# A change to a kernel

A Trainium2 kernel in raw Bass. Each change is traced through the code before it is run; then its result is given, and at the end why.

## The inputs

From the reference program:

~~~python
D_MODEL = 1024
BATCH = 1
SEQ = 1024
DEPTH = 1
CHUNK = 64
Q_BLOCK = 128
PLE_DIM = 256
D_FF = 4 * D_MODEL
EPS = 1e-6
GLA_HEADS = 4
GLA_DK = D_MODEL // 16
GLA_DV = D_MODEL // 8
GLA_GATE_RANK = 16
GLA_TAU = 16.0
GLA_WIDTH = GLA_HEADS * GLA_DV
MLA_HEADS = 8
MLA_NOPE = 64
MLA_ROPE = 32
MLA_V = 64
MLA_QK = MLA_NOPE + MLA_ROPE
MLA_Q_RANK = 256
MLA_KV_RANK = 128
MLA_WIDTH = MLA_HEADS * MLA_V
ROPE_THETA = 10000.0
D_MIX = GLA_WIDTH + MLA_WIDTH
IN_SPLITS = (GLA_HEADS * GLA_DK, GLA_HEADS * GLA_DK, GLA_WIDTH, GLA_GATE_RANK,
             GLA_WIDTH, MLA_Q_RANK, MLA_KV_RANK, MLA_ROPE)
D_IN = (GLA_HEADS * GLA_DK * 2 + GLA_WIDTH * 2 + GLA_GATE_RANK
        + MLA_Q_RANK + MLA_KV_RANK + MLA_ROPE)
CTX_LEN = 256
GRID_W = 64
N_MIXERS = 3
N_ATTN = (DEPTH + 2) // N_MIXERS
N_FNET = (DEPTH + 1) // N_MIXERS
N_RWKV = DEPTH // N_MIXERS
NORM_EPS = 1e-6
DA_HEADS = 8
DA_HEAD_DIM = D_MODEL // DA_HEADS // 2
ROPE_BASE = 10000.0
SUBLN_EPS = 1e-5
FN_GROUPS = 8
def setup_inputs(seed=0):
    out = dict(first_inputs(seed))
    for name, value in second_inputs(seed + 1).items():
        if name != "x":
            out[name + "_2"] = value
    return out
def setup_inputs(seed=0):
    import zlib
    import numpy as np
    out = dict(_drawn_inputs(seed))
    spreads = {}
    factors = {'gla_gate_b': 3.049,
     'mla_q_norm': 7.237,
     'mla_kv_norm': 3.843,
     'qk_norm_q': 6.832,
     'qk_norm_k': 6.745,
     'ple_norm': 4.795,
     'b_ple_gate': 4.874,
     'ctx_2': 8.0,
     'c_ctx_2': 7.507,
     'norm_gain_2': 8.0,
     'ada_b_2': 8.0,
     'final_gain_2': 7.722,
     'da_lam_q_2': 8.0,
     'da_lam_k_2': 8.0,
     'da_subln_gain_2': 22.15}
    for name, (base, spread) in spreads.items():
        noise = np.random.default_rng([zlib.crc32(name.encode()), seed]).standard_normal(out[name].shape)
        drawn = base * np.exp(spread * noise) if base else spread * noise
        out[name] = jnp.asarray(drawn.astype(out[name].dtype))
    for name, factor in factors.items():
        out[name] = (out[name] * factor).astype(out[name].dtype)
    return out
~~~

## The kernel

This version passes the check below. Parts that the changes do not touch are left out, as marked.

~~~python
from contextlib import ExitStack
import concourse.bass as bass
from concourse import mybir
F32 = mybir.dt.float32
F32R = mybir.dt.float32r
I32 = mybir.dt.int32
ALU = mybir.AluOpType
ACT = mybir.ActivationFunctionType
AX = mybir.AxisListType
P = 128
S = 1024
D = 1024
TT = S // P
# ... lines 14 to 19 left out
GH, GDK, GDV, GR = 4, 64, 128, 16
MH, MNOPE, MROPE, MV, MQK = 8, 64, 32, 64, 96
# ... lines 22 to 34 left out
class Chip:
# ... lines 36 to 38 left out
        self.Xhi, self.Xlo = Tiles(), Tiles()
        self.out_stored = nc.alloc_semaphore("out_stored")
    def sb(self, name, shape, dt=F32, ctx=None):
        return (ctx or self.ctx).enter_context(self.nc.sbuf_tensor(name, shape, dt))
# ... lines 43 to 46 left out
    def banks(self, name, ctx, n=8):
        return [ctx.enter_context(self.nc.psum_tensor(f"{name}{i}", [P, NCOL], F32)) for i in range(n)]
    def sem(self, name, ctx):
        s = self.nc.alloc_semaphore(name)
        self.used.append(s)
        return s
    def renew_semaphores(self):
        nc, used = self.nc, self.used
        with nc.Block() as block:
            @block.gpsimd
            def _(pool):
                numbers = sorted(s.num for s in used)
                at = 0
                for i in range(1, len(numbers) + 1):
                    if i == len(numbers) or numbers[i] != numbers[i - 1] + 1:
                        nc.gpsimd.sem_clear(range(numbers[at], numbers[i - 1] + 1))
                        at = i
# ... lines 64 to 92 left out
def half_parts(c, gain, bias=None, load=None):
# ... lines 94 to 96 left out
def norm_transpose(nc, chip, name, parts):
# ... lines 98 to 102 left out
    with ExitStack() as ctx:
# ... lines 104 to 109 left out
        banks = c.banks(f"{name}_ps", ctx)
        loaded = {t: c.sem(f"{name}_loaded{t}", ctx) for t in loads}
        ss_ready, mean_ready, rstd_ready, scaled_ready, turned, hi_ready, full_ready, lo_ready = (
# ... lines 113 to 119 left out
        def bank_of(n):
            h, k = divmod(n, KT)
            tile_list, gain, bias, out, at = parts[h]
# ... lines 123 to 129 left out
        def _(act):
# ... lines 131 to 135 left out
            for n in range(N):
                bank, k, cols, gain, bias, (hi, _) = bank_of(n)
                act.wait_ge(turned, n + 1)
                if bias is None:
                    nc.scalar.activation(hi[:, k, cols], bank, ACT.Copy, scale=gain[:, k:k + 1]).then_inc(hi_ready, 1)
                else:
                    nc.scalar.activation(hi[:, k, cols], bank, ACT.Identity, scale=gain[:, k:k + 1],
                                         bias=bias[:, k:k + 1]).then_inc(hi_ready, 1)
        @block.gpsimd
        def _(pool):
# ... lines 146 to 154 left out
            for n in range(N if full is not None else 0):
                bank, k, cols, _, _, (hi, lo) = bank_of(n)
                pool.wait_ge(full_ready, n + 1)
                nc.gpsimd.tensor_tensor(lo[:, k, cols], full[:, n % 3, 0:bank.shape[1]], hi[:, k, cols].bitcast(F32),
                                        ALU.subtract).then_inc(lo_ready, 1)
        @block.vector
        def _(dve):
            def shifted(n):
                bank, k, cols, gain, bias, _ = bank_of(n)
                dve.wait_ge(hi_ready, n + 1)
# ... lines 165 to 173 left out
            for h in range(len(parts)):
                for n in range(h * KT, (h + 1) * KT):
# ... lines 176 to 179 left out
                    dve.wait_ge(hi_ready, n + 1)
                    nc.vector.scalar_tensor_tensor(out=lo[:, k, cols], in0=bank, scalar=gain[:, k:k + 1],
                                                   in1=hi[:, k, cols].bitcast(F32), op0=ALU.mult,
                                                   op1=ALU.subtract).then_inc(lo_ready, 1)
# ... lines 184 to 195 left out
class Weights:
    def __init__(self, chip, name, ctx, groups, done=None):
# ... lines 198 to 203 left out
        self.hi_ready = c.sem(f"{name}_w_hi_ready", ctx)
# ... lines 205 to 212 left out
    def load_chunk(self, sp, n):
# ... lines 214 to 216 left out
        at = 0
        for piece in (ap if isinstance(ap, list) else [ap]):
            w = piece.shape[1]
            sp.dma_start(self.stage[:, n % SLOTS, at:at + w], piece).then_inc(self.loaded[n % SLOTS], 16)
# ... lines 221 to 227 left out
    def split_hi(self, act, n):
# ... lines 229 to 233 left out
        self.nc.scalar.activation(self.hi[:, g % 2, k, 0:w], self.stage[:, n % SLOTS, 0:w], ACT.Copy)\
            .then_inc(self.hi_ready, 1)
# ... lines 236 to 238 left out
    def split_lo_chunk(self, pool, n):
        g, k, _ = self.chunks[n]
        pool.wait_ge(self.hi_ready, n + 1)
# ... lines 242 to 260 left out
def project_and_prepare(nc, chip, a, d):
    c = chip
    GW = 256
    ZW = GR + MQR + MKVR + MROPE
# ... lines 265 to 286 left out
    with ExitStack() as ctx:
        sb = lambda n, s, dt=F32: c.sb("pp_" + n, s, dt, ctx=ctx)
        sem = lambda n: c.sem("pp_" + n, ctx)
        free = c.H[:].rearrange("p a n -> p (a n)")
        zc = free[:, 0:TT * ZW].rearrange("p (t n) -> p t n", t=TT)
        at = TT * ZW
# ... lines 293 to 340 left out
        roped, turned, hi_ready, lo_ready = sem("roped"), sem("turned"), sem("hi_ready"), sem("lo_ready")
# ... lines 342 to 365 left out
        def _(sp):
# ... lines 367 to 380 left out
            sp.dma_start(gq[:], a["qk_norm_q"].to_broadcast([P, MQK])).then_inc(loaded, 16)
            sp.dma_start(gk[:], a["qk_norm_k"].to_broadcast([P, MQK])).then_inc(loaded, 16)
            sp.dma_start(pos_i[:], a["positions"][0].rearrange("(t p) -> p t", p=P)).then_inc(loaded, 16)
            sp.dma_start(freq[:], a["inv_freq"].to_broadcast([P, 16])).then_inc(loaded, 16)
# ... lines 385 to 469 left out
        def _(act):
            def split_hi(g, k):
# ... lines 472 to 475 left out
                nc.scalar.activation(w_hi[:, k, columns(g)], raw, ACT.Copy).then_inc(w_hi_ready, 1)
            def split_up(n):
                act.wait_ge(u_loaded[n], 16)
                nc.scalar.activation(u_dst[n][0], w_f[:, n, 0:u_rows[n].shape[1]], ACT.Copy).then_inc(u_hi_ready, 1)
# ... lines 480 to 483 left out
            def take(n):
                g, o = outs[n]
                act.wait_ge(result_ready, n + 1)
                if g == 0:
                    nc.scalar.activation(zc[:, o, :], p_bank[n % 2][:, 0:ZW], ACT.Copy).then_inc(copied, 1)
# ... lines 489 to 498 left out
                nc.scalar.activation(held, bank, ACT.Silu if g >= 5 else ACT.Copy,
                                     scale=GDK ** -0.5 if g == 1 else 1.0).then_inc(copied, 1)
                if n > first_out[1]:
                    store(n - 1)
            def latents_high(t):
                act.wait_ge(loaded, 16 * 6)
                act.wait_ge(c_turned, t + 1)
                for j in range(3):
                    nc.scalar.activation(cT_hi[:, t % 2, j, :], c_bank[:, j * P:(j + 1) * P], ACT.Copy,
                                         scale=gc[:, j:j + 1]).then_inc(c_hi, 1)
# ... lines 509 to 522 left out
            def values_high(t):
                if t:
                    act.wait_ge(v_out, 32 * t)
                for g in range(2):
                    nc.scalar.activation(v_hi[:, 4 * g:4 * g + 4, :],
                                         up_bank[2 + g][:].rearrange("p (h n) -> p h n", h=4)[:, :, MNOPE:],
                                         ACT.Copy).then_inc(v_hi_ready, 1)
            def high(t, m):
# ... lines 531 to 534 left out
                nc.scalar.activation(qk_hi[:, q, 4 * g:4 * g + 4, :],
                                     turn_bank[0:MQK].rearrange("p (h n) -> p h n", h=4), ACT.Copy).then_inc(hi_ready, 1)
# ... lines 537 to 541 left out
            for s in range(STEPS):
# ... lines 543 to 547 left out
                if s < len(slots):
                    n, part = slots[s]
# ... lines 550 to 572 left out
        def _(dve):
# ... lines 574 to 586 left out
            def latents_low(t):
                dve.wait_ge(c_hi, 3 * t + 3)
                for j in range(3):
                    nc.vector.scalar_tensor_tensor(
                        out=cT_lo[:, t % 2, j, :], in0=c_bank[:, j * P:(j + 1) * P], scalar=gc[:, j:j + 1],
                        in1=cT_hi[:, t % 2, j, :].bitcast(F32), op0=ALU.mult, op1=ALU.subtract).then_inc(c_lo, 1)
# ... lines 593 to 648 left out
            def rope(t, q):
# ... lines 650 to 661 left out
                nc.vector.tensor_tensor(x1, rop[:, b, 0], rop[:, b, 1], ALU.subtract).then_inc(roped, 1)
                nc.vector.tensor_tensor(x2, rop[:, b, 2], rop[:, b, 3], ALU.add).then_inc(roped, 1)
            def low(t, m):
                q, g = divmod(m, 2)
                dve.wait_ge(hi_ready, 4 * t + m + 1)
                nc.vector.tensor_tensor(qk_lo[:, q, 4 * g:4 * g + 4, :],
                                        turn_bank[0:MQK].rearrange("p (h n) -> p h n", h=4),
                                        qk_hi[:, q, 4 * g:4 * g + 4, :].bitcast(F32), ALU.subtract).then_inc(lo_ready, 1)
# ... lines 670 to 697 left out
        def _(pe):
            def project(s):
                n, part = slots[s]
# ... lines 701 to 771 left out
def gated_linear_attention(nc, chip, a, d):
    c = chip
    CH = 4
    UT = CH * P
    UNITS = [(h, p) for h in range(TT // CH) for p in range(GH // 2)]
# ... lines 777 to 779 left out
    CHUNKS = len(UNITS) * CH
    BLOCKS = ([(0, 0, P, 0, P)] + [(1, at, 64, 0, 64) for at in range(0, P, 64)] +
              [(NQ - 1, at, 32, 0, 32) for at in range(0, P, 32)] + [(2, at, 16, 16, 16) for at in range(0, P, 32)])
    with ExitStack() as ctx:
        sb = lambda n, s, dt=F32: c.sb("gla_" + n, s, dt, ctx=ctx)
        sem = lambda n: c.sem("gla_" + n, ctx)
        qT, kT = sb("qT", [P, 2, S]), sb("kT", [P, 2, S])
        v = c.H[:, 0:TT // 2, :].rearrange("p a (b n) -> p (a b) n", n=GH * GDV)
        gate = c.H[:, TT // 2:TT, :].rearrange("p a (b n) -> p (a b) n", n=GH * GDV)
        glow = sb("glow", [P, TT, GR])
# ... lines 790 to 796 stand in the diff
        diff = sb("diff", [P, 2, UT])
        expo = sb("expo", [P, 2, UT])
        expn = sb("expn", [P, UT])
        qs = sb("qs", [P, 2, NQ + 1, UT])
        ks = sb("ks", [P, 2, NQ + 1, UT])
        dec = sb("dec", [P, 2, CH])
        state = sb("state", [P, 2, 2 * GDV])
        st = sb("st", [P, 4, P])
        kdt = sb("kdt", [P, 2, P])
        o_sq = sb("o_sq", [P, 2 * GDV])
        o_ss, o_ms, o_rs = sb("o_ss", [P, 2]), sb("o_ms", [P, 2]), sb("o_rs", [P, 2, 2])
        on = sb("on", [P, 2, CH, 2 * GDV])
        banks = c.banks("gla_ps", ctx)
        PIECES = 2 * (3 * D // NCOL)
# ... lines 811 to 816 left out
            sem(x) for x in ("cond_loaded", "cond_ready", "ada_w_used", "ada_row_ready"))
        ada_w_loaded = [sem(f"ada_w_loaded{i}") for i in range(4)]
        ada_b_loaded, ada_stored = [[sem(f"{x}{i}") for i in range(2)] for x in ("ada_b_loaded", "ada_stored")]
# ... lines 820 to 826 stand in the diff
        mag_ready, low_ready, ln_ready, b_ready = sem("mag_ready"), sem("low_ready"), sem("ln_ready"), sem("b_ready")
        diff_ready, exp_ready, q_used, k_used = sem("diff_ready"), sem("exp_ready"), sem("q_used"), sem("k_used")
        scored, st_ready, st_used = sem("scored"), sem("st_ready"), sem("st_used")
        kd_turned, kdt_ready, update_ready, state_ready = (
            sem("kd_turned"), sem("kdt_ready"), sem("update_ready"), sem("state_ready"))
        o_squared, o_summed, o_rstd, o_done = (
# ... lines 833 to 838 stand in the diff
            for place, src, s in (
                (glow[:], d["zc"].rearrange("t p n -> p t n"), loaded), (w2[:], a["gla_gate_w2"][0], loaded),
                (gb[:], a["gla_gate_b"][0].rearrange("(k p) -> p k", p=P), loaded),
                (qT[:, :, first], d["gqk"][0:2, :, first].rearrange("k p s -> p k s"), qk_loaded[0]),
# ... lines 843 to 849 stand in the diff
            ):
                sp.dma_start(place, src).then_inc(s, 16)
            sp.dma_start(cond_in[:, :, 0], a["c_2"][0].rearrange("(k p) -> p k", p=P)).then_inc(cond_loaded, 16)
# ... lines 853 to 856 left out
            for m in range(PIECES):
                g, half = divmod(m, 2)
                cols = slice(g * NCOL, (g + 1) * NCOL)
# ... lines 860 to 863 left out
                if half == 0:
                    if g >= 2:
                        store_row(g - 2)
                    sp.dma_start(ada_b[:, g % 2], a["ada_b_2"][:, cols].to_broadcast([2, NCOL]))\
                        .then_inc(ada_b_loaded[g % 2], 16)
            for g in (PIECES // 2 - 2, PIECES // 2 - 1):
                store_row(g)
            for i in range(2):
                sp.wait_ge(ada_stored[i], 16 * (PIECES // 4))
        @block.gpsimd
        def _(pool):
# ... lines 875 to 883 left out
            def prep(u, part):
                h, p = UNITS[u]
                kk = kT[:, p, h * UT:(h + 1) * UT]
                pool.wait_ge(qk_loaded[h], 32)
                if u >= 2 and part == 1:
                    pool.wait_ge(st_used, 2 * CH * (u - 1))
                for need, src, dst in ((), ((1, expo[:, 0], 0), (2, expo[:, 1], 1)), ((3, expo[:, 0], 2), (5, expn[:], 3)),
                                       ((7, expo[:, 1], 4),))[part]:
                    pool.wait_ge(exp_ready, 7 * u + need)
                    nc.gpsimd.tensor_tensor(ks[:, u % 2, dst], kk, src, ALU.mult).then_inc(k_used, 1)
            def chunk(n):
                pool.wait_ge(o_summed, n + 1)
                step(nc.gpsimd.tensor_scalar(o_ms[:], o_ss[:], 1.0 / GDV, EPS, ALU.mult, ALU.add))
                if n >= 2:
                    pool.wait_ge(o_done, n - 1)
# ... lines 899 to 913 stand in the diff
            act.wait_ge(gl_turned, 1)
            nc.scalar.activation(glowT[:, 0:NCOL], banks[0][0:GR, :], ACT.Copy).then_inc(gl_ready, 1)
            nc.scalar.activation(glowT[:, NCOL:S], banks[1][0:GR, :], ACT.Copy).then_inc(gl_ready, 1)
# ... lines 917 to 921 left out
            def prep(u, part):
                h, p = UNITS[u]
                if part == 0:
                    act.wait_ge(pre_ready, u + 1)
                    if u:
                        act.wait_ge(b_ready, u)
                    nc.scalar.activation(mag[:], banks[0][:], ACT.Abs, bias=gb[:, p:p + 1]).then_inc(mag_ready, 1)
                    act.wait_ge(mag_ready, u + 1)
                    step(nc.scalar.activation(mag[:], mag[:], ACT.Exp, scale=-1.0))
                    nc.scalar.activation(mag[:], mag[:], ACT.Ln, bias=1.0).then_inc(ln_ready, 1)
                def level(i):
                    act.wait_ge(diff_ready, 5 * u + i + 1)
                    if i == 2:
                        act.wait_ge(q_used, 5 * u + 1)
                        act.wait_ge(k_used, 5 * u + 1)
                    elif u:
                        act.wait_ge(q_used, 5 * u)
                        act.wait_ge(k_used, 5 * u)
                    step(nc.scalar.activation(diff[:, i % 2], diff[:, i % 2], ACT.Abs))
                    nc.scalar.activation(expo[:, i % 2], diff[:, i % 2], ACT.Exp, scale=-1.0 / TAU).then_inc(exp_ready, 1)
                if part == 1:
                    level(0)
                    level(1)
                if part == 2:
                    level(2)
                    act.wait_ge(diff_ready, 5 * u + 4)
                    act.wait_ge(q_used, 5 * u + 2)
                    act.wait_ge(k_used, 5 * u + 2)
                    nc.scalar.activation(expo[:, 1], diff[:, 1], ACT.Exp, scale=1.0 / TAU).then_inc(exp_ready, 1)
                    nc.scalar.activation(expn[:], diff[:, 1], ACT.Exp, scale=-1.0 / TAU).then_inc(exp_ready, 1)
                if part == 3:
                    act.wait_ge(q_used, 5 * u + 3)
                    act.wait_ge(k_used, 5 * u + 3)
                    nc.scalar.activation(expo[:, 0], b[:], ACT.Exp, scale=1.0 / TAU).then_inc(exp_ready, 1)
                    act.wait_ge(diff_ready, 5 * u + 5)
                    act.wait_ge(q_used, 5 * u + 4)
                    nc.scalar.activation(expo[:, 1], diff[:, 0], ACT.Exp, scale=1.0 / TAU).then_inc(exp_ready, 1)
            def keys(n):
                act.wait_ge(kd_turned, n + 1)
                if n >= 2:
                    act.wait_ge(update_ready, n - 1)
                nc.scalar.activation(kdt[:, n % 2], banks[5][:, 0:P], ACT.Copy).then_inc(kdt_ready, 1)
            def square(n):
                act.wait_ge(st_used, 2 * (n + 1))
                if n:
                    act.wait_ge(o_summed, n)
                nc.scalar.activation(o_sq[:], banks[3 + n % 2][:, 0:2 * GDV], ACT.Square).then_inc(o_squared, 1)
            def out(u):
# ... lines 970 to 979 stand in the diff
            def part(g):
                act.wait_ge(ada_w_used, 2 * (g + 1))
# ... lines 982 to 997 stand in the diff
        @block.vector
        def _(dve):
# ... lines 1000 to 1006 left out
            def difference(slot, block_len, ref, sign=1):
                bb = b[:].rearrange("p (n t) -> p n t", t=block_len)
                rr = bb[:, :, ref:ref + 1].to_broadcast([P, UT // block_len, block_len])
                o = diff[:, slot].rearrange("p (n t) -> p n t", t=block_len)
                return nc.vector.tensor_tensor(o, bb, rr, ALU.subtract) if sign > 0 else \
                    nc.vector.tensor_tensor(o, rr, bb, ALU.subtract)
            def prep(u, part):
                h, p = UNITS[u]
                qq = qT[:, p, h * UT:(h + 1) * UT]
                par = u % 2
                dve.wait_ge(qk_loaded[h], 32)
                def decayed(i, need, src):
                    dve.wait_ge(exp_ready, 7 * u + need)
                    nc.vector.tensor_tensor(qs[:, par, i], qq, src, ALU.mult).then_inc(q_used, 1)
                if part == 0:
                    dve.wait_ge(mag_ready, u + 1)
                    nc.vector.tensor_scalar(low[:], banks[0][:], gb[:, p:p + 1], 0.0, ALU.add, ALU.min)\
                        .then_inc(low_ready, 1)
                    dve.wait_ge(low_ready, u + 1)
                    dve.wait_ge(ln_ready, u + 1)
                    step(nc.vector.tensor_tensor(low[:], low[:], mag[:], ALU.subtract))
                    if u:
                        dve.wait_ge(exp_ready, 7 * u)
                    nc.vector.tensor_tensor_scan(b[:], reset[:], low[:], 0.0, ALU.mult, ALU.add).then_inc(b_ready, 1)
                    dve.wait_ge(b_ready, u + 1)
                    if u >= 2:
                        dve.wait_ge(st_used, 2 * CH * (u - 1))
                    difference(0, 2 * LEVELS[0], LEVELS[0] - 1).then_inc(diff_ready, 1)
                    difference(1, 2 * LEVELS[1], LEVELS[1] - 1).then_inc(diff_ready, 1)
                if part == 1:
                    decayed(0, 1, expo[:, 0])
                    difference(0, 2 * LEVELS[2], LEVELS[2] - 1).then_inc(diff_ready, 1)
                    decayed(1, 2, expo[:, 1])
                    step(difference(1, 16, 7))
                    nc.vector.tensor_scalar(diff[:, 1], diff[:, 1], 80.0 * TAU, -80.0 * TAU, ALU.min, ALU.max)\
                        .then_inc(diff_ready, 1)
                if part == 2:
                    decayed(2, 3, expo[:, 0])
                    difference(0, P, P - 1, -1).then_inc(diff_ready, 1)
                if part == 3:
                    decayed(3, 4, expo[:, 1])
                    dve.wait_ge(exp_ready, 7 * u + 6)
                    nc.vector.tensor_copy(dec[:, par], expo[:, 0].rearrange("p (c t) -> p c t", t=P)[:, :, P - 1])\
                        .then_inc(dve_step, 1)
                    steps[0] += 1
                    decayed(4, 6, expo[:, 0])
            def mask(n):
# ... lines 1054 to 1060 left out
            def advance(n):
                u, i = divmod(n, CH)
                h, p = UNITS[u]
                dve.wait_ge(update_ready, n + 1)
                dve.wait_ge(st_used, 2 * (n + 1))
                for hd in range(2):
                    rows, cols = slice(64 * hd, 64 * hd + 64), slice(GDV * hd, GDV * (hd + 1))
# ... lines 1068 to 1074 left out
                nc.vector.tensor_reduce(out=o_ss[:], in_=o_sq[:].rearrange("p (h n) -> p h n", h=2), op=ALU.add,
                                        axis=AX.X).then_inc(o_summed, 1)
            def finish(n):
# ... lines 1078 to 1084 stand in the diff
                for hd in range(2):
                    cols = slice(GDV * hd, GDV * (hd + 1))
                    last = nc.vector.scalar_tensor_tensor(
                        out=on[:, u % 2, i, cols], in0=banks[3 + n % 2][:, cols], scalar=o_rs[:, n % 2, hd:hd + 1],
                        in1=gate[:, t, (2 * p + hd) * GDV:(2 * p + hd + 1) * GDV], op0=ALU.mult, op1=ALU.mult)
                last.then_inc(o_done, 1)
            def out(u):
# ... lines 1092 to 1099 stand in the diff
                dve.wait_ge(ada_b_loaded[g % 2], 16 * (g // 2 + 1))
                if g >= 2:
                    dve.wait_ge(ada_stored[g % 2], 16 * (g // 2))
                nc.vector.tensor_tensor(ada_row[:, g % 2], banks[7][0:2, :], ada_b[:, g % 2], ALU.add)\
                    .then_inc(ada_row_ready, 1)
            nc.vector.tensor_reduce(out=pick[:], in_=c.ident[:].rearrange("p (j c) -> p c j", c=32)[:, 0:2, :], op=ALU.add,
                                    axis=AX.X).then_inc(pick_ready, 1)
            for i in range(CH):
# ... lines 1108 to 1124 stand in the diff
            out(len(UNITS) - 1)
        @block.tensor
        def _(pe):
# ... lines 1128 to 1133 left out
            def gates(u):
                h, p = UNITS[u]
                if u:
                    pe.wait_ge(low_ready, u)
                if u >= 3:
                    pe.wait_ge(lo_ready, 2 * (u - 2))
                nc.tensor.matmul(banks[0][:], w2[:, p * P:(p + 1) * P], glowT[:, h * UT:(h + 1) * UT],
                                 start=True, stop=True).then_inc(pre_ready, 1)
            def scores(n):
                u, i = divmod(n, CH)
                par = u % 2
                tok = slice(i * P, (i + 1) * P)
# ... lines 1146 to 1162 left out
            def outputs(n):
                u, i = divmod(n, CH)
                h, p = UNITS[u]
                t, par = h * CH + i, u % 2
                tok = slice(i * P, (i + 1) * P)
                vv = v[:, t, 2 * p * GDV:(2 * p + 2) * GDV]
                pe.wait_ge(kdt_ready, n + 1)
                if n:
                    pe.wait_ge(state_ready, n)
                nc.tensor.matmul(banks[6][:, 0:2 * GDV], kdt[:, n % 2], vv, start=True, stop=True)\
                    .then_inc(update_ready, 1)
                if n >= 2:
                    pe.wait_ge(o_done, n - 1)
                ob = banks[3 + n % 2]
                nc.tensor.matmul(ob[:, 0:2 * GDV], qs[:, par, NQ, tok], state[:, p], start=True, stop=True,
                                 skip_group_check=True)
                for hd in range(2):
                    m = 2 * n + hd
                    pe.wait_ge(st_ready, m + 1)
                    last = nc.tensor.matmul(ob[:, GDV * hd:GDV * (hd + 1)], st[:, m % 4],
                                            vv[:, GDV * hd:GDV * (hd + 1)], start=False, stop=True,
                                            skip_group_check=True)
                    last.then_inc(st_used, 1)
            def out(u):
                pe.wait_ge(o_done, (u + 1) * CH)
                ahead = min(u + 3, len(UNITS))
                pe.wait_ge(mag_ready, ahead)
                pe.wait_ge(low_ready, ahead)
                for hd in range(2):
                    if 2 * u + hd:
                        pe.wait_ge(lo_ready, 2 * u + hd)
                    for i in range(CH):
                        last = nc.tensor.transpose(banks[0][:, i * P:(i + 1) * P], on[:, u % 2, i, GDV * hd:GDV * (hd + 1)],
# ... lines 1196 to 1209 left out
            def modulate_sum(g):
                pe.wait_ge(pick_ready, 1)
# ... lines 1212 to 1229 stand in the diff
                    else:
# ... lines 1231 to 1236 stand in the diff
    HEADS_OUT = GH * GDV // P
    QT = S // P
# ... lines 1239 to 1241 left out
    KB = QT + 1
    CHUNKS = 3
# ... lines 1244 to 1255 left out
    def products(g):
        r = 2 * g % PER
        out = []
        for base, place, keys in ((W, 0, QT - r), (0, QT - r, r + 2)):
            for j in range(keys):
                skip = P if j == keys - 1 else 0
                for low in (False, True):
                    out.append((slice(base + skip, base + W), j, place + j, skip, low, j == 0 and not low))
        return out
    with ExitStack() as ctx:
        sb = lambda n, s, dt=F32: c.sb("ma_" + n, s, dt, ctx=ctx)
        sem = lambda n: c.sem("ma_" + n, ctx)
# ... lines 1268 to 1282 left out
        inv_ready, prob_ready, turned, hi_ready, lo_ready = (
            sem(x) for x in ("inv_ready", "prob_ready", "turned", "hi_ready", "lo_ready"))
# ... lines 1285 to 1298 left out
        def _(sp):
# ... lines 1300 to 1312 left out
            for i in range(2):
                for place, at in ((c.mod_bias[:, i], 0), (mod_scale[:, i], D)):
                    sp.dma_start(place, d["mod_row"][i, at:at + D].rearrange("(k p) -> p k", p=P)).then_inc(mod_loaded, 16)
            sp.wait_ge(x_loaded, 16)
        @block.gpsimd
        def _(pool):
            row = mask_f[MQK:MQK + 1]
            nc.gpsimd.memset(row, 0.0).then_inc(mask_ready, 1)
            pool.wait_ge(mask_ready, 1)
            nc.gpsimd.memset(row[:, 0, 0:64], 1e30).then_inc(mask_ready, 1)
            nc.gpsimd.memset(row[:, 1, 64:P], 1.0).then_inc(mask_ready, 1)
# ... lines 1324 to 1331 left out
            def low_out(g):
# ... lines 1333 to 1335 left out
                nc.gpsimd.tensor_tensor(place_of(c.Xlo, g), o_sum[x].rearrange("p (a n) -> p a n", n=W),
                                        place_of(c.Xhi, g).bitcast(F32), ALU.subtract).then_inc(o_lo, 1)
# ... lines 1338 to 1343 left out
        def _(pe):
            pe.wait_ge(mask_copied, 4)
            def score(u, z):
# ... lines 1347 to 1356 left out
                keys = blocks * P
# ... lines 1358 to 1380 left out
            def values(n):
# ... lines 1382 to 1384 left out
                if half == 0:
                    pe.wait_ge(lo_ready, CHUNKS * n)
# ... lines 1387 to 1416 left out
        def _(act):
# ... lines 1418 to 1423 left out
            def exp(u, z):
                _, blocks, first = parts(u)[z]
                act.wait_ge(low_score_ready, 2 * u + z + 1)
                if u >= BUF:
                    act.wait_ge(turned, CHUNKS * (u - BUF + 1))
# ... lines 1429 to 1431 left out
            def high(u, i):
# ... lines 1433 to 1437 left out
                nc.scalar.activation(pT_hi[:, u // 2 % 2, place:place + blocks, b * P:(b + 1) * P],
                                     turn_bank[m % 2][:, 0:blocks * P].rearrange("p (j q) -> p j q", q=P), ACT.Copy)\
                    .then_inc(hi_ready, 1)
            def copy_low(g):
# ... lines 1442 to 1444 left out
                nc.scalar.activation(o_low[:], o_bank[MV:2 * MV, :], ACT.Copy).then_inc(o_low_ready, 1)
# ... lines 1446 to 1464 left out
        def _(dve):
# ... lines 1466 to 1473 left out
            def low(u, i):
# ... lines 1475 to 1477 left out
                dve.wait_ge(hi_ready, m + 1)
                nc.vector.tensor_tensor(pT_lo[where],
                                        turn_bank[m % 2][:, 0:blocks * P].rearrange("p (j q) -> p j q", q=P),
                                        pT_hi[where].bitcast(F32), ALU.subtract).then_inc(lo_ready, 1)
# ... lines 1482 to 1504 left out
def project_into_residual(nc, chip, name, weights, gate=None):
    c = chip
    groups = [[weights[k * P:(k + 1) * P, n * NCOL:(n + 1) * NCOL] for k in range(KT)] for n in range(HALVES)]
    with ExitStack() as ctx:
# ... lines 1509 to 1513 left out
        gate_loaded = c.sem(f"{name}_gate_loaded", ctx)
        part = c.sb(f"{name}_part", [P, 2, NCOL], ctx=ctx) if gate is not None else None
        squares = c.sb(f"{name}_squares", [P, D], ctx=ctx)
        summed = c.sem(f"{name}_summed", ctx)
        banks = c.banks(f"{name}_ps", ctx)
# ... lines 1519 to 1521 left out
        def _(sp):
            if gate is not None:
                sp.dma_start(gate_sb[:], gate).then_inc(gate_loaded, 16)
# ... lines 1525 to 1549 left out
        def _(dve):
            if gate is not None:
                dve.wait_ge(gate_loaded, 16)
            for n, (g, t) in enumerate(outs):
# ... lines 1554 to 1556 left out
                if gate is not None:
                    nc.vector.tensor_tensor(part[:, n % 2], src, gate_sb[:, cols], ALU.mult).then_inc(gated, 1)
# ... lines 1559 to 1561 left out
def mlp(nc, chip, a):
# ... lines 1563 to 1565 left out
    with ExitStack() as ctx:
        sb = lambda n, s, dt=F32: c.sb("mlp_" + n, s, dt, ctx=ctx)
        sem = lambda n: c.sem("mlp_" + n, ctx)
# ... lines 1569 to 1581 left out
        def rows(n):
# ... lines 1583 to 1587 left out
            at = g * NCOL + j * P
# ... lines 1589 to 1596 left out
        def _(pool):
            for n in range(G * 2 * KT):
                which, k = divmod(n % (2 * KT), KT)
                pool.wait_ge(w_hi_ready, n + 1)
                nc.gpsimd.tensor_tensor(w_lo[:, which, k], stage[:, n % SLOTS], w_hi[:, which, k].bitcast(F32),
                                        ALU.subtract).then_inc(w_lo_ready, 1)
        @block.scalar
        def _(act):
            def split(n):
# ... lines 1606 to 1610 left out
                nc.scalar.activation(w_hi[:, which, k], stage[:, n % SLOTS], ACT.Copy).then_inc(w_hi_ready, 1)
# ... lines 1612 to 1686 left out
def ple(nc, chip, a):
# ... lines 1688 to 1695 left out
    with ExitStack() as ctx:
        sb = lambda n, s, dt=F32: c.sb("ple_" + n, s, dt, ctx=ctx)
        sem = lambda n: c.sem("ple_" + n, ctx)
        gate_ready = sem("gate_ready")
# ... lines 1700 to 1704 left out
        banks = c.banks("ple_ps", ctx)
        loaded, bias_loaded = [sem(f"loaded{i}") for i in range(2)], sem("bias_loaded")
        turned, hi_ready, lo_ready = sem("turned"), sem("hi_ready"), sem("lo_ready")
# ... lines 1708 to 1712 left out
        def _(sp):
            for h in range(2):
# ... lines 1715 to 1718 left out
                if h == 0:
                    sp.dma_start(bias[:], a["b_ple_gate"].to_broadcast([P, D])).then_inc(bias_loaded, 16)
# ... lines 1721 to 1747 left out
        def _(act):
            for n in range(4):
                h, k = divmod(n, PK)
                act.wait_ge(turned, n + 1)
                nc.scalar.activation(pT_hi[:, k, h * NCOL:(h + 1) * NCOL], banks[n][:], ACT.Copy).then_inc(hi_ready, 1)
            w.split_hi_group(act, 0)
            w.split_hi_group(act, 1)
            def square(t):
                act.wait_ge(added, TT + t + 1)
                if t:
                    act.wait_ge(summed, t)
                nc.scalar.activation(squares, c.H[:, t, :], ACT.Square,
                                     accum_out=c.sums[:, t:t + 1]).then_inc(summed, 1)
# ... lines 1761 to 1770 left out
        def _(dve):
            for n in range(4):
                h, k = divmod(n, PK)
                dve.wait_ge(hi_ready, n + 1)
# ... lines 1775 to 1778 left out
            for n in range(2 * TT):
                half, t = divmod(n, TT)
                cols = slice(half * NCOL, (half + 1) * NCOL)
                dve.wait_ge(gate_ready, n + 1)
# ... lines 1783 to 1790 left out
def differential_project(nc, chip, a, d, ctx_hi, ctx_lo):
# ... lines 1792 to 1803 left out
    with ExitStack() as ctx:
        sb = lambda n, s, dt=F32: c.sb("dp_" + n, s, dt, ctx=ctx)
        sem = lambda n: c.sem("dp_" + n, ctx)
# ... lines 1807 to 1812 left out
        banks = c.banks("dp_ps", ctx, BANKS)
        turn = [ctx.enter_context(nc.psum_tensor(f"dp_turn{i}", [P, 2 * NCOL], F32)) for i in range(2)]
        loaded = sem("loaded")
        dve_step, doubled, roped, turned, hi_ready, lo_ready, stored = (
            sem("dve_step"), sem("doubled"), sem("roped"), sem("turned"), sem("hi_ready"), sem("lo_ready"), sem("stored"))
# ... lines 1818 to 1875 left out
        def _(act):
# ... lines 1877 to 1894 left out
            for n, (g, o) in enumerate(outs):
# ... lines 1896 to 1901 left out
                if g in Q_G + K_G:
                    act.wait_ge(turned, n + 1)
                    r = rows_of(g)
                    nc.scalar.activation(out_hi[0:r], turn[n % 2][0:r], ACT.Copy, scale=Q_SCALE if g in Q_G else 1.0)\
                        .then_inc(hi_ready, 1)
                else:
                    act.wait_ge(result_ready, n + 1)
                    nc.scalar.activation(out_hi[:, 0:NCOL] if g in V_G else out_hi[:, 0:NCOL].bitcast(F32),
                                         banks[n % BANKS][:], ACT.Copy if g in V_G else ACT.Silu).then_inc(hi_ready, 1)
# ... lines 1911 to 1914 left out
        def _(dve):
# ... lines 1916 to 1921 left out
            def low(n):
                g, o = outs[n]
                dve.wait_ge(hi_ready, n + 1)
                if g in Q_G:
                    nc.vector.scalar_tensor_tensor(out=out_hi[64:P, :], in0=turn[n % 2][64:P, :], scalar=Q_SCALE,
                                                   in1=out_hi[64:P, :].bitcast(F32), op0=ALU.mult,
                                                   op1=ALU.subtract).then_inc(lo_ready, 1)
# ... lines 1929 to 1931 left out
                elif g in V_G:
                    nc.vector.tensor_tensor(out_lo[:, 0:NCOL], banks[n % BANKS][:], out_hi[:, 0:NCOL].bitcast(F32),
                                            ALU.subtract).then_inc(lo_ready, 1)
# ... lines 1935 to 1968 left out
def differential_attention(nc, chip, a, d):
    c = chip
    K = S + CTX
    KB = K // P
    QT = S // P
    N = DH * QT
    CHUNKS = -(-KB // 4)
    BUF = 4
    PIECES = [(at, min(at + NCOL, K)) for at in range(0, K, NCOL)]
    STEPS = range(-3, N + 2)
    HALF = (range(0, KB // 2), range(KB // 2, KB))
    with ExitStack() as ctx:
        sb = lambda n, s, dt=F32: c.sb("da_" + n, s, dt, ctx=ctx)
        sem = lambda n: c.sem("da_" + n, ctx)
# ... lines 1983 to 2002 left out
        turned, hi_ready, lo_ready = sem("turned"), sem("hi_ready"), sem("lo_ready")
# ... lines 2004 to 2011 left out
        def _(sp):
# ... lines 2013 to 2024 left out
            sp.dma_start(lam_in[:, 0], a["da_lam_q_2"].to_broadcast([P, 2, DD])).then_inc(lam_loaded, 16)
            sp.dma_start(lam_in[:, 1], a["da_lam_k_2"].to_broadcast([P, 2, DD])).then_inc(lam_loaded, 16)
# ... lines 2027 to 2042 left out
        def _(pe):
# ... lines 2044 to 2058 left out
            def turn(n, i):
# ... lines 2060 to 2063 left out
                elif i == 2:
                    pe.wait_ge(lo_ready, CHUNKS * n + 2)
# ... lines 2066 to 2197 left out
def head_norm_project(nc, chip, a, d):
# ... lines 2199 to 2208 left out
    with ExitStack() as ctx:
        sb = lambda n, s, dt=F32: c.sb("hp_" + n, s, dt, ctx=ctx)
        sem = lambda n: c.sem("hp_" + n, ctx)
# ... lines 2212 to 2215 left out
        gain = sb("gain", [P, 1])
        band = sb("band", [P, 2 * DH])
        rows = sb("rows", [DH, DH, P])
        gate = sb("gate", [P, D])
        sum_bank = c.banks("hp_sum", ctx, 1)[0]
        wide_bank = c.banks("hp_wide", ctx, 2)
        banks = c.banks("hp_ps", ctx, BANKS)
        gain_loaded, gain_ready, gate_loaded, band_ready, eps_ready, rows_ready = (
# ... lines 2224 to 2227 left out
        squared, summed, logged, rstd_ready, wide_ready, scaled, y_ready, hi_ready, lo_ready = (
# ... lines 2229 to 2279 left out
        def _(act):
            def square(n):
                half, h = divmod(n, DH)
                act.wait_ge(o_loaded[h], 16 * (half + 1))
                if n >= 2:
                    act.wait_ge(summed, n - 1)
                nc.scalar.activation(sq[:, n % 2], o[:, h], ACT.Square).then_inc(squared, 1)
# ... lines 2287 to 2372 left out
        def _(dve):
# ... lines 2374 to 2381 left out
            def scale(n):
# ... lines 2383 to 2418 left out
def final_norm(nc, chip, a, out):
    c = chip
    with ExitStack() as ctx:
        sb = lambda n, s, dt=F32: c.sb("fn_" + n, s, dt, ctx=ctx)
        sem = lambda n: c.sem("fn_" + n, ctx)
        gain, ms, rs = sb("gain", [P, D]), sb("ms", [P, TT]), sb("rs", [P, TT])
# ... lines 2425 to 2527 left out
~~~

## The check

Each version is built for the chip and then run in the instruction-level simulator with its race detector on. The run must end, and the outputs must be finite and agree with the reference within bounds. A version can fail by a data race, a semaphore race, a deadlock, NaN or inf, wrong values, a read of memory that it has not written, or a refusal by the build. The simulator fills memory that was never written with NaN and refuses most reads of bytes that still belong to an earlier tile. The race detector takes semaphore waits and drains, with what follows from them, as order. Queue order serves between TensorE's matmuls and transposes, except in the row-tile case below; on another engine it does not order a compute instruction's write after an earlier compute instruction's read, whatever the distance. It also counts as data races, when nothing orders them, two engines on one PSUM bank and 32-partition quadrant, reads included; two matmuls from different row tiles of one tiling mode into one bank and quadrant; and two Pool instructions in which different Q7 cores both read or both write the same 16 partitions, the cores being counted from each operand's start partition. A wait on an engine's compute instruction covers its earlier compute instructions. Most reads of SBUF or PSUM bytes last written under another tensor's name are refused, padding included.

## Change 1, to the kernel above

~~~diff
--- before.py
+++ after.py
@@ -790,7 +790,7 @@
         glowT = sb("glowT", [GR, S])
         w2 = sb("w2", [GR, 2 * P])
         gb = sb("gb", [P, 2])
-        gain = sb("gain", [P, GDV])
+        gain = sb("gain", [P, 1])
         causal = sb("causal", [P, P])
         reset = sb("reset", [P, UT])
         low, mag, b = sb("low", [P, UT]), sb("mag", [P, UT]), sb("b", [P, UT])
@@ -820,7 +820,6 @@
         loaded, mask_loaded, v_loaded, gate_loaded = (
             sem(x) for x in ("loaded", "mask_loaded", "v_loaded", "gate_loaded"))
         qk_loaded = [sem(f"qk_loaded{i}") for i in range(2)]
-        gate_ready = sem("gate_ready")
         ready0 = sem("ready0")
         gl_turned, gl_ready, pre_ready = sem("gl_turned"), sem("gl_ready"), sem("pre_ready")
         act_step, dve_step, pool_step = sem("act_step"), sem("dve_step"), sem("pool_step")
@@ -833,6 +832,9 @@
             sem("o_squared"), sem("o_summed"), sem("o_rstd"), sem("o_done"))
         turned, hi_ready, lo_ready = sem("turned"), sem("hi_ready"), sem("lo_ready")
         block = ctx.enter_context(nc.Block())
+        def due(n):
+            w, part = divmod(n + 1, CH)
+            return [(w + 1, part)] if n >= 0 and w + 1 < len(UNITS) else []
         @block.sync
         def _(sp):
             first, second = slice(0, UT), slice(UT, S)
@@ -843,7 +845,7 @@
                 (kT[:, :, first], d["gqk"][2:4, :, first].rearrange("k p s -> p k s"), qk_loaded[0]),
                 (causal[:], a["gla_causal"], mask_loaded),
                 (v, d["gv"].rearrange("t p n -> p t n"), v_loaded),
-                (gain[:], a["gla_out_norm"].to_broadcast([P, GDV]), gate_loaded),
+                (gain[:], a["gla_out_norm"][0].rearrange("(p o) -> p o", o=1), gate_loaded),
                 (gate, d["gr"].rearrange("t p n -> p t n"), gate_loaded),
                 (qT[:, :, second], d["gqk"][0:2, :, second].rearrange("k p s -> p k s"), qk_loaded[1]),
                 (kT[:, :, second], d["gqk"][2:4, :, second].rearrange("k p s -> p k s"), qk_loaded[1]),
@@ -899,15 +901,9 @@
                 nc.gpsimd.tensor_tensor(o_rs[:, n % 2], o_ms[:], c.minus_half[:, 0:2], ALU.pow).then_inc(o_rstd, 1)
             for i in range(CH):
                 prep(0, i)
-            pool.wait_ge(gate_loaded, 32)
             for n in range(CHUNKS):
-                u, i = divmod(n, CH)
-                if n < TT:
-                    g = gate[:, n].rearrange("p (h n) -> p h n", h=GH)
-                    nc.gpsimd.tensor_tensor(g, g, gain[:].unsqueeze(1).to_broadcast([P, GH, GDV]), ALU.mult)\
-                        .then_inc(gate_ready, 1)
-                if u + 1 < len(UNITS):
-                    prep(u + 1, i)
+                for w, i in due(n):
+                    prep(w, i)
                 chunk(n)
         @block.scalar
         def _(act):
@@ -970,10 +966,11 @@
                 h, p = UNITS[u]
                 for i in range(2):
                     act.wait_ge(turned, 2 * u + i + 1)
-                    nc.scalar.activation(c.Xhi[:, 2 * p + i, h * UT:(h + 1) * UT], banks[0][:], ACT.Copy)\
-                        .then_inc(hi_ready, 1)
+                    nc.scalar.activation(c.Xhi[:, 2 * p + i, h * UT:(h + 1) * UT], banks[0][:], ACT.Copy,
+                                         scale=gain[:, 0:1]).then_inc(hi_ready, 1)
             for i in range(CH):
                 prep(0, i)
+            prep(1, 0)
             act.wait_ge(cond_loaded, 32)
             act.wait_ge(ready0, 3)
             nc.scalar.activation(cond[:, :, 0:2], cond_in[:], ACT.Silu).then_inc(cond_ready, 1)
@@ -982,16 +979,17 @@
                 if g:
                     act.wait_ge(ada_summed, g)
                 nc.scalar.activation(ada_part[:], banks[7][:], ACT.Copy).then_inc(ada_part_ready, 1)
+            act.wait_ge(gate_loaded, 32)
             keys(0)
             for n in range(CHUNKS):
                 u, i = divmod(n, CH)
-                if u + 1 < len(UNITS):
-                    prep(u + 1, i)
+                if n + 1 < CHUNKS:
+                    keys(n + 1)
+                for w, x in due(n):
+                    prep(w, x)
+                square(n)
                 if n % 2 and n < PIECES:
                     part(n // 2)
-                if n + 1 < CHUNKS:
-                    keys(n + 1)
-                square(n)
                 if i == 1 and u:
                     out(u - 1)
             out(len(UNITS) - 1)
@@ -1078,7 +1076,8 @@
                 u, i = divmod(n, CH)
                 h, p = UNITS[u]
                 t = h * CH + i
-                dve.wait_ge(gate_ready, t + 1)
+                if n == 0:
+                    dve.wait_ge(gate_loaded, 32)
                 dve.wait_ge(o_rstd, n + 1)
                 if i == 0 and u >= 2:
                     dve.wait_ge(turned, 2 * (u - 1))
@@ -1092,8 +1091,9 @@
                 h, p = UNITS[u]
                 for i in range(2):
                     dve.wait_ge(hi_ready, 2 * u + i + 1)
-                    nc.vector.tensor_tensor(c.Xlo[:, 2 * p + i, h * UT:(h + 1) * UT], banks[0][:],
-                                            c.Xhi[:, 2 * p + i, h * UT:(h + 1) * UT].bitcast(F32), ALU.subtract)\
+                    at = (slice(None), 2 * p + i, slice(h * UT, (h + 1) * UT))
+                    nc.vector.scalar_tensor_tensor(out=c.Xlo[at], in0=banks[0][:], scalar=gain[:, 0:1],
+                                                   in1=c.Xhi[at].bitcast(F32), op0=ALU.mult, op1=ALU.subtract)\
                         .then_inc(lo_ready, 1)
             def row(g):
                 dve.wait_ge(ada_summed, g + 1)
@@ -1108,17 +1108,18 @@
                 prep(0, i)
             dve.wait_ge(mask_loaded, 16)
             mask(0)
+            prep(1, 0)
             for n in range(CHUNKS):
                 u, i = divmod(n, CH)
-                if n % 2 == 0 and 0 < n <= PIECES:
-                    row(n // 2 - 1)
-                if u + 1 < len(UNITS):
-                    prep(u + 1, i)
                 if n + 1 < CHUNKS:
                     mask(n + 1)
                 if n:
                     finish(n - 1)
+                if n % 2 == 0 and 0 < n <= PIECES:
+                    row(n // 2 - 1)
                 advance(n)
+                for w, x in due(n):
+                    prep(w, x)
                 if i == 1 and u:
                     out(u - 1)
             finish(CHUNKS - 1)
@@ -1212,18 +1213,14 @@
                 pe.wait_ge(ada_part_ready, g + 1)
                 nc.tensor.matmul(banks[7][0:2, :], pick[:], ada_part[:], start=True, stop=True).then_inc(ada_summed, 1)
             gates(0)
+            gates(1)
             scores(0)
             pe.wait_ge(v_loaded, 16)
             for n in range(CHUNKS):
                 u, i = divmod(n, CH)
-                if i == 0 and u + 1 < len(UNITS):
-                    gates(u + 1)
-                if i == 3 or n + 1 == CHUNKS:
-                    outputs(n)
                 if n + 1 < CHUNKS:
                     scores(n + 1)
-                if i != 3:
-                    outputs(n)
+                outputs(n)
                 if n < PIECES:
                     if n % 2 == 0:
                         modulate(n // 2)
@@ -1231,6 +1228,8 @@
                         modulate_sum(n // 2)
                 if i == 1 and u:
                     out(u - 1)
+                if i == 2 and u + 2 < len(UNITS):
+                    gates(u + 2)
             out(len(UNITS) - 1)
 def latent_attention(nc, chip, a, d):
     c = chip
~~~

### Trace

1. Hunks in order, with no judgement.
 - `gain` shrinks from [P, GDV] to [P, 1].
 - The semaphore `gate_ready` is removed.
 - `due(n)` is added. It names the (unit, part) to prepare in trip n.
 - The `gain` DMA source becomes a [128, 1] view, still on `gate_loaded`.
 - Pool loses the gate-times-gain product and its `gate_loaded` wait, and calls `prep` through `due`.
 - ACT `out` scales banks[0] by `gain[:, 0:1]`. ACT gains `prep(1, 0)` up front and a `gate_loaded` wait. Its trip order becomes keys(n+1), due preps, square(n), part, out.
 - DVE `finish` waits on `gate_loaded` at n == 0. DVE `out` becomes a `scalar_tensor_tensor` with `gain`.
 - DVE gains `prep(1, 0)` after `mask(0)`. Its trip order becomes mask, finish, row, advance, due preps, out.
 - PE gains `gates(1)` up front. Its trip order becomes scores(n+1), outputs(n), modulation, out, then `gates(u + 2)` at i == 2.

2. Constants: TT = 8 and CH = 4, so there are two values of h, two of p, 4 units and CHUNKS = 16. `PIECES` is 12 with NCOL 512. For `due`: n=0 gives (1,1), n=1 gives (1,2), n=2 gives (1,3), n=3 gives (2,0), n=7 gives (3,0), n=10 gives (3,3), and n=11 to 15 give nothing. With `prep(1, 0)` up front, every part of units 1 to 3 occurs once on ACT and DVE. Pool never calls prep(1,0), but part 0 there has the empty tuple and only a `qk_loaded` wait that later parts repeat. Coverage is complete.

3. Gain. Does the scale lie on the right axis? `nc.tensor.transpose(banks[0][:, i * P:(i + 1) * P], on[..., GDV*hd...])` puts the 128 value columns on partitions, so a per-partition gain equals the old per-column gain. ACT takes a [P,1] scale pointer, and the DVE instruction has one PSUM tensor input (banks[0]), one SBUF tensor and a pointer scalar. The Trainium skill's PSUM page allows one PSUM tensor input, and pointer scalars do not count. The hi/lo pair is then gain*bank rounded, and gain*bank minus hi. `norm_transpose` has the same arithmetic.

4. Who writes `gain` and `gate` before the reads? Two DMAs raise `gate_loaded` to 32. ACT waits 32 before `keys(0)`, and DVE waits 32 in finish(0), ahead of its own `out`. Since 32 is the full sum of both DMAs, a partial arrival cannot satisfy it. No printed use of `gate_ready` remains in `gated_linear_attention`.

5. Early `gates(1)` on banks[0]. It waits `low_ready` 1. DVE's low instruction follows `dve.wait_ge(mag_ready, u + 1)`, so both unit-0 readers of the bank are finished. ACT prep(1,0) waits `pre_ready` 2 and `b_ready` 1, and the latter covers DVE's reading of `mag`. DVE prep(1,0) waits `exp_ready` 7, which ACT has raised in prep(0,0..3), so `b` and `diff` are free. `scores(0)` follows gates(1) on PE, and mask(0) precedes prep(1,0) on DVE. Neither depends on the other in reverse, so the prologue proceeds.

6. PE later. gates(2) at n=2 waits `low_ready` 2, already met by prep(1,0). out(0) at n=5 waits `mag_ready` and `low_ready` 3, met by prep(2,0) at n=3. gates(3) at n=6 waits `lo_ready` 2, raised by DVE out(0) at n=5. Bank 0 alternates in a consistent order.

7. ACT against DVE inside a trip. The old order had DVE prep before `advance(n)`, and ACT prep before `square(n)`. DVE now runs `advance(n)` first, while ACT still runs prep before `square(n)`. Does any ACT part need the same part on DVE? The `q_used` counts per unit are: part 1 gives 2 (decayed 0, 1), part 2 gives 1 (decayed 2), part 3 gives 2 (decayed 3, 4).

8. Trip n=0, prep(1,1). ACT needs `diff_ready` 6 and 7, `q_used` 5 and `k_used` 5. DVE prep(1,0) makes `diff_ready` 7, and unit 0 makes the other two 5. Closed. Trip n=1, prep(1,2). ACT needs `diff_ready` 8 and 9, `q_used` 6 and 7, `k_used` 6 and 7. DVE and Pool prep(1,1) at n=0 supply them. Closed.

9. Trip n=2, prep(1,3). ACT first waits `q_used` 8 and `k_used` 8, supplied by the (1,2) parts at n=1, and issues the sixth exp. It then meets `act.wait_ge(diff_ready, 5 * u + 5)`, which is 10 and met at n=1, and next `act.wait_ge(q_used, 5 * u + 4)`, which is 9. After DVE prep(1,2) the count is 5 + 3 = 8. The ninth increment is `decayed(3, 4, expo[:, 1])`, the first instruction of DVE prep(1,3). In DVE trip 2 that stands after `advance(2)`.

10. Does `advance(2)` need anything ACT issues after that wait? The `tensor_reduce` of `o_sq` into `o_ss` with `.then_inc(o_summed, 1)` stands between the body of `advance` and `def finish`. The lines just before it are left out. The printed DVE loop calls only mask, finish, row, advance, prep and out, so the reduce is reached through `advance`. It is one per trip: finish(15) after the loop needs `o_rstd` 16, and Pool's chunk(15) needs `o_summed` 16, so advance(n) must produce sum n+1.

11. The third reduce reads `o_sq` as written by ACT `square(2)`, which raises `o_squared` to 3. The wait on it is in the left-out lines, but a correct read must have it: with `o_sq` a single buffer, the passing code could not otherwise order the reduce after ACT's write. In ACT trip 2, `square(2)` comes after the due prep.

12. The cycle: ACT sits at `q_used` >= 9 in prep(1,3), before square(2). DVE sits in advance(2) at `o_squared` >= 3, before `decayed(3)`, which makes 9. No other printed line increments `q_used`. Both engines' instruction streams run in order, so neither wait can be passed.

13. Can another engine break it? Pool chunk(2) waits `o_summed` 3, which is behind the same reduce. PE scores(4) at n=3 needs the unit-1 operands, also behind DVE prep(1,3). Neither increments `q_used` or `o_squared`. In the old order DVE prep(1,3) ran before its trip's advance, so `q_used` 9 did not depend on that trip's square.

14. Other moved waits. row(0) on DVE at n=2 comes before advance(2) and needs `ada_summed` 1 from PE trip 1, with ACT part(0) after square(1). Those are reached. The moved keys(n+1), now before the due preps, needs scores(n+1) and `update_ready` n, both earlier on PE. Neither fails before trip 2, and no unordered access showed in the prologue or trips 0 and 1.

15. Forecast: the gain move holds, but the reorder of DVE's `advance` ahead of the due prep closes a loop with ACT's prep-before-square order. It is met at n=2 on every schedule, before any output is complete. The remaining doubt is the hidden `o_squared` wait, which the data flow requires. The run should stop with ACT and DVE waiting on each other.

Verdict before the run: it deadlocks (chance of passing: 3 in 100).

### Result

The version deadlocked.

~~~text
DeadlockException: Deadlock detected!
simulate(): machine quiescent with 8 timeline(s) still parked — deadlock:
  Core 0: DVE waits for ACT, ACT waits for DVE.
  Core 0: DVE is stuck at I-4046 (EventSemaphore, just before kernel.py:1073): gla_o_squared (Sem214) is 2 and must be >= 3. ACT I-3757 (Activation, kernel.py:964) would add 1, but comes 2 instructions after I-3754, where ACT is stuck; 13 more instructions would add to it.
  Core 0: ACT is stuck at I-3754 (Activation, kernel.py:954): gla_q_used (Sem205) is 8 and must be >= 9. DVE I-4050 (TensorTensor, kernel.py:1018) would add 1, but comes 3 instructions after I-4046, where DVE is stuck; 11 more instructions would add to it.
  Core 0: PE is stuck at I-4534 (EventSemaphore, just before kernel.py:1152): gla_q_used (Sem205) is 8 and must be >= 10. DVE I-4050 (TensorTensor, kernel.py:1018) would add 1, but comes 3 instructions after I-4046, where DVE is stuck; 11 more instructions would add to it.
  Core 0: SP is stuck at I-3496 (DMACopy, kernel.py:858): gla_ada_row_ready (Sem177) is 1 and must be >= 2. DVE I-4095 (TensorTensor, kernel.py:1103) would add 1, but comes 33 instructions after I-4046, where DVE is stuck; 4 more instructions would add to it.
  Core 0: PL is stuck at I-3561 (TensorTensor, kernel.py:895): gla_exp_ready (Sem204) is 13 and must be >= 14. ACT I-3754 (Activation, kernel.py:954) would add 1, but ACT is stuck at it; 14 more instructions would add to it.
~~~

## Trying a fix

Step 12 found it: DVE holds at gla_o_squared 2 of 3 before decayed(3), ACT at gla_q_used 8 of 9 before square(2). PE, SP and PL queue behind them. Moving square(n) ahead of ACT's due preps supplies the missing order and keeps DVE's early advance.

~~~diff
--- before.py
+++ after.py
@@ -986,7 +986,7 @@
                 if n + 1 < CHUNKS:
                     keys(n + 1)
+                square(n)
                 for w, x in due(n):
                     prep(w, x)
-                square(n)
                 if n % 2 and n < PIECES:
                     part(n // 2)
~~~

square(2) needs only `st_used` 6 and `o_summed` 2, so advance(2) completes and decayed(3) makes `q_used` 9. The same holds for part 3 at trips 6 and 10. The modulation parts fall on odd trips, where the due parts are 0 and 2 and need earlier trips only. The remaining risk is a hidden wait in `scores`, `mask` or the modulation that trips 0 to 2 did not reach; counts and buffers are unchanged. Chance of passing: 88 in 100.

The patched version passed the check.

The pass confirms that `square(n)` ahead of ACT's due preps clears the hold in simulation; the patched version was not run on a chip. The patch cures the fault: a reordering alone, with no wait added. It gives up the start of ACT's due preps ahead of `square(n)`: they now stand behind its waits too, `st_used` 2(n + 1) among them. DVE's early `advance(n)` and the gain move stay. No other printed place shows the same slip.

## Why change 1 failed

Two in-order engines hang when each waits for an increment that the other has placed behind its own wait. The rule comes from the code's waits, with the Trainium skill's PSUM page on strict FIFO queues for ScalarE and VectorE. In the passing kernel DVE's `prep` stood ahead of `advance(n)`.

On a chip it would hang too: the skill's debugging page names unsatisfiable waits as a cause (not run).

The trace in hindsight. The forecast was right, by the true cause. Steps 9 to 12 decided it, and they hold. Steps 10 and 11 rested on left-out lines for the `o_squared` wait inside `advance`; the message confirms it. Step 13 inferred PE's dependence on unit 1, which the message bears out. The pass of the patched version supports the gain move and the early `gates(1)` of steps 3 to 6 in the simulator only, and not each hunk alone.

To carry over. When one engine's preparation is moved behind its main step, count for each semaphore whether another engine, directly or through a third, waits on an increment from that preparation before raising what the main step needs.
